# A change to a kernel

A Trainium2 kernel in raw Bass. Each change is traced through the code before it is run; then its result is given, and at the end why.

## The inputs

From the reference program:

~~~python
D_MODEL = 1024
BATCH = 1
SEQ = 512
DEPTH = 2
HEAD_DIM = 64
ROPE_DIMS = HEAD_DIM // 4
ROPE_THETA = 500000.0
Q_BLOCK = 128
CONV_W = 3
CONV_WIDTH = 512
DIFF_HEADS = 4
DIFF_V_DIM = 2 * HEAD_DIM
NSA_HEADS = 8
NSA_GROUPS = 2
NSA_HPG = NSA_HEADS // NSA_GROUPS
CMP_BLOCK = 32
CMP_STRIDE = 16
SEL_BLOCK = 64
SEL_TOPK = 16
N_LOCAL_SEL = 2
WINDOW = 512
PHI_HIDDEN = 128
BRANCH_WIDTH = 512
N_BRANCHES = 3
D_FF = 2816
ALPHA = (2 * DEPTH) ** 0.25
BETA = (8 * DEPTH) ** -0.25
LN_EPS = 1e-5
NEG = -1e30
BIG = 1e30
COL_SIZES = (CONV_WIDTH, CONV_WIDTH, CONV_WIDTH,
             DIFF_HEADS * 2 * HEAD_DIM, DIFF_HEADS * 2 * HEAD_DIM, DIFF_HEADS * DIFF_V_DIM,
             NSA_HEADS * HEAD_DIM, 6 * NSA_GROUPS * HEAD_DIM, N_BRANCHES * NSA_HEADS,
             N_BRANCHES * D_MODEL)
D_IN = sum(COL_SIZES)
SPLIT_POINTS = tuple(int(c) for c in np.cumsum(COL_SIZES)[:-1])
N_MIXERS = 2
N_A_LAYERS = (DEPTH + 1) // 2
N_B_LAYERS = DEPTH // 2
RMS_EPS = 1e-6
def setup_inputs(seed=0):
    out = dict(first_inputs(seed))
    for name, value in second_inputs(seed + 1).items():
        if name != "x":
            out[name + "_2"] = value
    return out
def setup_inputs(seed=0):
    import zlib
    import numpy as np
    out = dict(_drawn_inputs(seed))
    spreads = {}
    factors = {'diff_lambda': 2.957,
     'diff_subln': 6.569,
     'ffn_conv_b': 3.234,
     'a_gate_b_2': 8.0,
     'b_w1_2': 8.0,
     'b_w2_2': 8.0,
     'b_a0_2': 3.055,
     'b_a1_2': 3.023,
     'b_a2_2': 3.154,
     'b_gn_b_2': 8.0,
     'nsa_cmp_pos': 4.416,
     'a_conv_b_2': 3.256,
     'a_b_out_2': 3.48}
    for name, (base, spread) in spreads.items():
        noise = np.random.default_rng([zlib.crc32(name.encode()), seed]).standard_normal(out[name].shape)
        drawn = base * np.exp(spread * noise) if base else spread * noise
        out[name] = __import__('jax').numpy.asarray(drawn.astype(out[name].dtype))
    for name, factor in factors.items():
        out[name] = (out[name] * factor).astype(out[name].dtype)
    return out
~~~

## The kernel

This version passes the check below. Parts that the changes do not touch are left out, as marked.

~~~python
import concourse.bass as bass
from concourse import mybir
from concourse.alu_op_type import AluOpType as ALU
from contextlib import ExitStack
import math
import numpy as np
F32 = mybir.dt.float32
F32R = mybir.dt.float32r
ACT = mybir.ActivationFunctionType
AXX = mybir.AxisListType.X
P = 128
S = 512
D = 1024
# ... lines 14 to 16 left out
HD = 64
# ... lines 18 to 30 left out
CHUNK = 8 * P
# ... lines 32 to 60 left out
for _name, _n in (("ident", P), ("lane", P), ("maskneg", P), ("mean", P), ("cmask", ST * NCMP),
# ... lines 62 to 74 left out
QU = 4
CH = 64
NC = S // CH
RU = NC * KT // QU
U_WO = 3
SUB = 32
# ... lines 81 to 120 left out
for _name, _n in (("mask1", 2 * CH), ("mask2", 2 * CH), ("upper", SUB), ("lower", SUB), ("reset", S), ("ones", P), ("sel", NHR + 30)):
# ... lines 122 to 152 left out
def build(nc, a, out, stop=None):
    ctx = ExitStack()
    with ctx:
# ... lines 156 to 159 left out
        ps = ctx.enter_context(nc.psum_tensor("ps", [P, 8, 512], F32))
# ... lines 161 to 176 left out
        Y, YL = over("Y", 44, 12), over("Y_lo", 44, 12, F32R)
# ... lines 178 to 212 left out
        CST = sb("CST", [P, NCST])
# ... lines 214 to 223 left out
        def cst(name):
            c, n = CCOL[name]
            return CST[:, c:c + n]
# ... lines 227 to 237 left out
        zc = sem("zc")
# ... lines 239 to 289 left out
        MNHF = MNH.bitcast(F32)
        MP = T[:, 0:4, :].rearrange("p k s -> p (k s)").rearrange("p (u h s) -> p u h s", u=2, h=MH)
        SPARE = RHF[:].rearrange("p j (e s) -> p (j e) s", e=2)
        VSGF = VSG[:].rearrange("p t n -> p (t n)")
        CSF = CS[:].rearrange("p t h n -> p (t h n)")
        cos0 = CCOL["cos"][0]
        MIX = [[T[:, n, :] for n in range(KT)], [SPARE[:, n, :] for n in range(KT)]]
        TW, TA_, TG = Y[0:HD, 8, :], Y[HD:P, 8, :], Y[:, 10, :]
        AR = over("AR", 8, 2 * KT).rearrange("p (a n) s -> p a n s", a=2)
        BH, KH, VH = Y[:, 0:KT, :], Z[:, 8:16, :], Z[:, 16:24, :]
        G2W = CST[:, cos0:cos0 + D]
        LEF = LE[:].rearrange("p a b c t -> p (a b c t)")
        STAGE = Y[:, 11, :].rearrange("p (i c h t) -> p i c h t", i=2, c=RC, h=2)
        SOLVE = Z[:, 24:28, :].rearrange("p k s -> p (k s)").rearrange("p (i s t) -> p i s t", i=2, s=SUB)
        DIAG = [t.rearrange("p (e n t) -> p e n t", e=2, n=KT)[:, e]
                for t in (VSGF[:, 0:S], VSGF[:, S:2 * S], LEF[:, 0:S], LEF[:, S:2 * S]) for e in range(2)]
        BLOCKS = [Y[:, 8, i * QU * SUB:(i + 1) * QU * SUB].rearrange("p (q t) -> p q t", q=QU) for i in range(4)]
        ZI = CSF[:, 2 * QU * HD:2 * QU * HD + QU * SUB].rearrange("p (q t) -> p q t", q=QU)
        XT0 = CSF[:, 2 * QU * HD + QU * SUB:3 * QU * HD + QU * SUB]
        PU = RS[:].rearrange("p (a q i) -> p a q i", a=2, q=QU)
        YTOK = [SPARE[:, 6, i * QU * HD:(i + 1) * QU * HD].rearrange("p (q i) -> p q i", q=QU) for i in range(2)]
        YSQ = SPARE[:, 7, 0:QU * HD].rearrange("p (q i) -> p q i", q=QU)
        GN1, GN2, GN3 = [SPARE[:, 7, QU * HD + i * QU:QU * HD + i * QU + QU] for i in range(3)]
        TMP = [RS[:], over("TMP", 72, 1)[:, 0, :]]
        LANES = []
        for L in range(2):
            if L == 0:
                g1, g2, bktok, vtok, xt = Y[:, 11, :], TMP[1], Y[:, 9, :], SOLVE_TMP[:, 0:QU * HD], XT0
            else:
                g1, g2, bktok, vtok, xt = Z[:, 24, :], Z[:, 25, :], Z[:, 26, :], Z[:, 27, 0:QU * HD], Z[:, 27, QU * HD:2 * QU * HD]
            LANES.append(dict(
                g1=g1.rearrange("p (q a t) -> p q a t", q=QU, a=2), g2=g2.rearrange("p (q a t) -> p q a t", q=QU, a=2),
                bktok=bktok.rearrange("p (b a q c) -> p b a q c", b=2, a=2, q=QU // 2),
                vtok=vtok.rearrange("p (q c) -> p q c", q=QU), xt=xt.rearrange("p (q t) -> p q t", q=QU),
                x0=BLOCKS[L], xd=BLOCKS[2 + L],
                sh=CSF[:, L * QU * HD:(L + 1) * QU * HD].rearrange("p (q i) -> p q i", q=QU)))
        ROWS = VSGF[:, 0:P]
        STATE = PAR[:, 0:KT * HD].rearrange("p (n i) -> p n i", n=KT)
# ... lines 328 to 337 stand in the diff
        def cst2(name, i=0, n=None):
            c, m = C2COL[name]
            return CST2[:, c + i:c + (m if n is None else i + n)]
        par2_in = sem("par2_in")
        cst2_in = sem("cst2_in")
        mem_in = sem("mem_in")
        xr2 = sem("xr2")
        t_ready = sem("t_ready")
        rms_sq, rms_var, rms_std, rms_inv, rms_fac = [sem(f"rms_{k}") for k in ("sq", "var", "std", "inv", "fac")]
        mem_y = sem("mem_y")
        out_add, in_add = sem("out_add"), sem("in_add")
        mup_s = sem("mup_s")
        OUT_BANK = {2: 5, 4: 0, 6: 5, 8: 5, 10: 0, 12: 5}
        OUT_AT = {i: at for at, i in enumerate((2, 4, 6, 8, 10, 12))}
        IN_AT = {i: at for at, i in enumerate((0, 3, 5, 9, 11))}
        GB = sb("GB", [P, KT])
        SQ2, QS = [RELU[:, 0, :], RELU[:, 1, :]], RELU[:, 2, :]
        SQX = Z[:, 0:KT, :]
        MSQ = Y[:, 0:4, :].rearrange("p t n -> p (t n)").rearrange("p (k s) -> p k s", k=KT)
        MSUM = Y[:, 4, 0:S2]
        MEM_FACTOR, MEM_FACTOR_T = SOLVE_TMP[:, 0:S2], MS[:, 0, 0:2]
        KEYS1 = Z[:, 24:28, :].rearrange("p k s -> p (k s)").rearrange("p (k s) -> p k s", k=KT)
        keys_moved = sem("keys_moved")
        lru_in = sem("lru_in")
        lru_dve = sem("lru_dve")
        LRU_CONV, LRU_Q, LRU_Y = 0, KT, 2 * KT
        lru_gate = sem("lru_gate")
        lru_rate = sem("lru_rate")
        lru_ea = sem("lru_ea")
        lru_m = sem("lru_m")
        scaled = sem("scaled")
        mq = sem("mq")
        mv = sem("mv")
        m_sc, m_max, m_exp, m_p, m_tr, m_pt, m_o = [sem(f"m_{k}") for k in ("sc", "max", "exp", "p", "tr", "pt", "o")]
        src_hi, src_lo = sem("src_hi"), sem("src_lo")
        mem_hi, mem_lo = sem("mem_hi"), sem("mem_lo")
        mup_r = sem("mup_r")
        mup = sem("mup")
# ... lines 376 to 382 left out
        rw = {k: sem(f"rw_{k}") for k in (
            "lora_a", "g2", "exp", "hat", "gram", "ext", "cut", "out0", "out1", "in", "solved", "back", "diag", "r", "prod", "bonus", "bv", "bias",
            "tr", "tok", "g1", "g1m", "x0", "xd", "xtd", "g2g", "g2m", "z", "zc", "xt1", "xt1c", "sh", "p", "pt", "ut", "utc",
            "kp",
            "y", "yc", "center", "sq", "var", "root", "yn", "yt", "out", "hi", "s")}
        D1 = nc.dram_tensor("diag_in", (KT, RC, 2, P, SUB), F32).ap()
        D2 = nc.dram_tensor("diag_out", (2, RC, KT // 2, 2, P, SUB), F32).ap()
# ... lines 390 to 392 left out
        def _(sp):
            for j in range(RING):
                sp.dma_start(ring[:, j, :], a["weights"][j]).then_inc(landed[j], 16)
                if j < 2:
                    for h in (2 * j, 2 * j + 1):
                        two = slice(2 * h, 2 * h + 2)
                        sp.dma_start(X[:, two, :], a["x"][:, two, :]).then_inc(x_in[h], 16)
            sp.dma_start(CST[:], a["cst"]).then_inc(cst_in, 16)
# ... lines 401 to 411 left out
        def _(pe):
# ... lines 413 to 419 left out
            def warm(bank, n, t=CST):
                for _ in range(n):
                    mm(ps[:, bank, :], cst("mean"), t[:, 0:S], start=True, stop=True)
# ... lines 423 to 466 left out
            def tokens(split, j, part, n, bank=0):
                pe.wait_ge(w_lo, split + 1)
                for t in range(ST):
                    for e in range(2):
                        k, c = 2 * part + e, slice(t * P, t * P + P)
# ... lines 472 to 474 left out
            def shift(l, i):
                pe.wait_ge(ln["dve"], (l * 2 + i) * LN_DVE + LN_FIRST)
                mm(ps[:, 4, :], cst("mean"), X[:, 0, :], start=True, stop=True).then_inc(ln["sums"], 1)
            def by_block(bank, src, start, stop):
                for b in range(ST):
                    ins = mm(ps[b * 32:b * 32 + 32, bank, 0:P], cst("mean")[:, 0:32], src[:, b * P:b * P + P], start=start, stop=stop)
                return ins
            def from_block(bank):
                for b in range(ST):
                    row = cst("ident")[:, b * 32:b * 32 + 1].to_broadcast([P, P])
                    ins = mm(ps[:, bank, b * P:b * P + P], row, RS[:, 0:P], start=True, stop=True)
                return ins
            def sums(l, i):
                at = l * 2 + i
                pe.wait_ge(ln["dve"], at * LN_DVE + LN_SUM)
                mm(ps[:, 4, :], cst("mean"), RS[:], start=True, stop=False)
# ... lines 491 to 493 left out
            def sums_of(l, i, n):
# ... lines 495 to 499 left out
                mm(ps[:, 4, :], cst("mean"), X[:, n, :], start=False, stop=last)
# ... lines 501 to 525 left out
            def turn(l, u, i):
# ... lines 527 to 533 left out
                for kb in range(qi + 1):
                    ins = nc.tensor.transpose(ps[:, 4 + i % 2, kb * P:kb * P + P],
                                              PROB[:, (u % 2) * 4 + m, kb * P:kb * P + P], cst("ident"))
# ... lines 537 to 561 left out
            for l in range(DEPTH):
# ... lines 563 to 568 left out
                first_quad(W0, 0, XH, XL, x_ready, l * 16, 2, (zc, l * C_Z), 1 if l == 0 else RING - 1)
                with pe.Fori(1, Z_DQ // RING) as i:
                    for j in range(RING):
                        pe.wait_ge(zc, l * C_Z + i * RING + (j + 1))
# ... lines 573 to 575 left out
                for q in range(Z_DQ // RING, C_Z // RING):
                    for j in range(RING):
                        pe.wait_ge(zc, l * C_Z + q * RING + (j + 1))
# ... lines 579 to 581 left out
                pe.wait_ge(zc, l * C_Z + C_Z + 4)
# ... lines 583 to 597 left out
                for kv in range(2):
                    ins = nc.tensor.transpose(ps[:, 6, kv * NB:kv * NB + NB], HB[:, kv, :], cst("ident")[0:NB, 0:NB])
# ... lines 600 to 618 left out
                def turn_cs(u, qi):
# ... lines 620 to 622 left out
                    for h in range(NH):
                        ins = nc.tensor.transpose(ps[0:NCMP, 4 + h // 4, (h % 4) * P:(h % 4) * P + P], CS[:, qi, h, :], cst("ident"))
# ... lines 625 to 648 left out
                def turn_diff():
# ... lines 650 to 652 left out
                    for c in range(4):
                        for t in range(ST):
                            ins = nc.tensor.transpose(ps[:, 4 + c, t * P:t * P + P], YB[:, t, c, :], cst("ident"))
# ... lines 656 to 720 left out
            def mem_squares():
                pe.wait_ge(scaled, 4 + KT)
                pe.wait_ge(mem_y, 1)
                mm(ps[:, 5, 0:S2], cst("mean"), MSUM, start=True, stop=True)
                for t in range(2):
                    ins = mm(ps[:, 5, S2 + t:S2 + t + 1], MSUM[:, t * P:t * P + P], cst("mean")[:, 0:1], start=True, stop=True)
# ... lines 727 to 732 left out
            def gemm(first, tiles, hi, lo, free, base, src, bank=0, event=None, before=None, skewed=False, second=None, third=None, lanes=RING - 1, late=None):
# ... lines 734 to 739 left out
                if event is not None:
                    other = (bank + RING) % 8
                    for j in range(RING):
                        if j == 1:
                            pe.wait_ge(in_add, IN_AT[event] + 1)
                            mm(ps[:, other + 3, :], cst("mean"), SQX[:, 0, :], start=True, stop=True).then_inc(rms_var, 1)
# ... lines 746 to 761 left out
            def tail(l):
# ... lines 763 to 766 left out
                def values(c):
                    half, j = c // RING, c % RING
                    pe.wait_ge(w_lo, n_split(B + c + half * C_MQ) + 1)
                    for t in range(2):
                        for e in range(2):
                            k, r = 2 * j + e, slice(e * 512, e * 512 + 512)
# ... lines 773 to 793 left out
                def turned2(qi):
                    pe.wait_ge(m_p, l * ST + qi + 1)
                    for kb in range(2):
                        if 1 <= qi < ST - 1:
                            pe.wait_ge(m_pt, l * 2 * ST + 2 * (qi - 1) + kb + 1)
                        for h in range(MH):
                            ins = nc.tensor.transpose(ps[:, MEM_TURNED[qi] + kb, h * P:h * P + P],
                                                      MP[:, qi % 2, h, kb * P:kb * P + P], cst("ident"))
# ... lines 802 to 871 left out
            for c in range(C_MK):
                if c == 1:
                    rms_spread(6)
                if c == 4:
                    for n in range(KT):
                        pe.wait_ge(rms_sq, 7 * KT + n + 1)
                        ins = mm(ps[:, 0, :], cst("mean"), SQX[:, n, :], start=(n == 0), stop=(n == KT - 1))
# ... lines 879 to 894 left out
            def head_cast(bank, n):
                for b in range(ST):
                    for e in range(2):
                        own = b * 32 + 2 * n + e
                        ins = mm(ps[e * HD:e * HD + HD, bank, b * P:b * P + P], cst("ident")[:, own:own + 1].to_broadcast([P, HD]), ROWS,
# ... lines 900 to 970 left out
            def diagonal_grams(n):
# ... lines 972 to 974 left out
                for c in range(RC):
                    for h in range(2):
                        rows, t = slice(h * HD, h * HD + HD), slice(c * P, c * P + P)
                        ins = mm(ps[:, 6 + (h ^ crossed(n)), t], BH[rows, n, t], AR[rows, 1, n, t], start=True, stop=True)
# ... lines 979 to 1028 left out
            def unit(u):
                c, L = u // 2, u % 2
                return LANES[L], QU * L, slice(c * CH, c * CH + CH), c
            def heads(first=0, end=QU // 2):
                for i in range(first, end):
                    for b in range(2):
                        for h in (0, HD):
                            k = h ^ HD * b
                            yield 2 * b + i, b, i, slice(h, h + HD), slice(k, k + HD)
            def turn_tokens(u):
                B, n0, t, c = unit(u)
                for e, src in enumerate((BH, KH)):
                    for q, b, i, rows, own in heads():
                        ins = mm(TOK_BK[own, b, (e * 2 + i) * HD:(e * 2 + i) * HD + HD], src[rows, n0 + q, t], cst("ident")[rows, rows],
                                 start=True, stop=True)
                for q, b, i, rows, own in heads():
                    ins = mm(TOK_V[own, b, i * HD:i * HD + HD], VH[rows, n0 + q, t], cst("ident")[rows, rows], start=True, stop=True)
                ins.then_inc(rw["tr"], 1)
            def grams(src, u, dst):
                B, n0, t, c = unit(u)
                for q, b, i, rows, own in heads():
                    ins = mm(dst[own, b, i * 2 * CH:i * 2 * CH + 2 * CH].rearrange("p (a t) -> p a t", a=2), src[rows, n0 + q, t],
                             AR[rows, :, n0 + q, t], start=True, stop=True)
                return ins
            def decay_grams(u):
                if u >= 3:
                    pe.wait_ge(rw["out"], u - 2)
                grams(BH, u, DECAY).then_inc(rw["g1"], 1)
# ... lines 1057 to 1059 left out
            def blocks_below(u):
                B, n0, t, c = unit(u)
                pe.wait_ge(rw["g1m"], u + 1)
                pe.wait_ge(rw["x0"], u + 1)
                for q in range(QU):
                    for b in (0, HD):
                        ins = mm(BELOW[b + SUB:b + HD, q * SUB:q * SUB + SUB], B["g1"][b:b + SUB, q, 1, SUB:HD],
                                 B["x0"][b:b + SUB, q, :], start=True, stop=True)
                ins.then_inc(rw["z"], 1)
            def inverse(u):
                B, n0, t, c = unit(u)
                pe.wait_ge(rw["xd"], u + 1)
                pe.wait_ge(rw["zc"], u + 1)
                for q in range(QU):
                    for b in (0, HD):
                        ins = mm(OFF[b:b + SUB, q * SUB:q * SUB + SUB], ZI[b + SUB:b + HD, q, :],
                                 B["xd"][b + SUB:b + HD, q, :], start=True, stop=True)
                ins.then_inc(rw["xt1"], 1)
            def key_parts(u):
                B, n0, t, c = unit(u)
                pe.wait_ge(rw["g2m"], u + 1)
                pe.wait_ge(rw["yc"], u)
                for a, dst in ((1, RIGHT), (0, OUTP)):
                    for q, b, i, rows, own in heads():
                        ins = mm(dst[own, b, i * HD:i * HD + HD], B["g2"][own, q, a, :], B["vtok"][own, q, :],
                                 start=(i == 0), stop=False)
                ins.then_inc(rw["kp"], 1)
            def state_parts(u):
                B, n0, t, c = unit(u)
                pe.wait_ge(rw["kp"], u + 1)
                if c >= 1:
                    pe.wait_ge(rw["sh"], u - 1)
                for q, b, i, rows, own in heads():
                    mm(RIGHT[own, b, i * HD:i * HD + HD], AR[rows, 1, n0 + q, t], B["sh"][rows, q, :], start=False,
                       stop=(i == QU // 2 - 1))
                for q, b, i, rows, own in heads():
                    ins = mm(OUTP[own, b, i * HD:i * HD + HD], AR[rows, 0, n0 + q, t], B["sh"][rows, q, :], start=False, stop=False)
                ins.then_inc(rw["p"], 1)
            def solution(u):
                B, n0, t, c = unit(u)
                pe.wait_ge(rw["xt1c"], u + 1)
                pe.wait_ge(rw["xtd"], u + 1)
                pe.wait_ge(rw["pt"], u + 1)
                for q, b, i, rows, own in heads():
                    ins = mm(SOL[own, b, i * HD:i * HD + HD], B["xt"][own, q, :], PU[own, 0, q, :], start=True, stop=True)
                ins.then_inc(rw["ut"], 1)
            def outputs(u):
                B, n0, t, c = unit(u)
                pe.wait_ge(rw["utc"], u + 1)
                for q, b, i, rows, own in heads():
                    ins = mm(OUTP[own, b, i * HD:i * HD + HD], B["g1"][own, q, 0, :], PU[own, 1, q, :], start=False, stop=(i == QU // 2 - 1))
                ins.then_inc(rw["y"], 1)
                if c < NC - 1:
                    for pair in (0, 1):
                        for q, b, i, rows, own in heads(pair, pair + 1):
                            mm(NEXT[rows, b, i * HD:i * HD + HD], B["bktok"][own, b, 0, i, :], PU[own, 1, q, :], start=True, stop=False)
                        for q, b, i, rows, own in heads(pair, pair + 1):
                            ins = mm(NEXT[rows, b, i * HD:i * HD + HD], B["bktok"][own, b, 1, i, :], B["vtok"][own, q, :], start=False, stop=True)
                    ins.then_inc(rw["s"], 1)
            def turn_output(u):
# ... lines 1120 to 1133 stand in the diff
            warm(7, 2, CST2)
            blocks_below(0)
            key_grams(0)
            inverse(0)
            key_parts(0)
# ... lines 1139 to 1146 stand in the diff
                if after:
                    decay_grams(u + 1)
                outputs(u)
                if after:
# ... lines 1151 to 1161 stand in the diff
                 late=lambda: pe.wait_ge(rw["out"], RU - 1))
            rms_out(8)
            tail(1)
        @block.scalar
        def _(act):
            av = nc.scalar.activation
            def round_chunk(quad, j):
                act.wait_ge(landed[j], quad * 16 + 16)
                av(RH[:, j, :], ring[:, j, :], ACT.Copy).then_inc(w_hi, 1)
            def ahead(quad, j, end=None):
                if end is None or quad * RING + j + 3 < end:
                    round_chunk(quad + (j + 3) // RING, (j + 3) % RING)
            def last_slot(quad):
                round_chunk(quad, RING - 1)
            def round_run(quad, before):
                act.wait_ge(used, before)
                for j in range(RING - 1):
                    round_chunk(quad, j)
            def squared(l, i, n):
                at = l * 2 + i
                if n == KT - 3:
                    av(JUNK[:], cst("eps"), ACT.Sqrt)
                act.wait_ge(ln["xc"], at * KT + n + 1)
                if n >= 2:
                    act.wait_ge(ln["qadd"], at * (KT - 3) + max(1, n - 2))
                av(SQ[n % 2], X[:, n, :], ACT.Square).then_inc(ln["act"], 1)
            def layer_norm(l, i, bias, following):
                s, at = ln, l * 2 + i
                slot = following * RING - 1
                act.wait_ge(s["sums"], at * LN_SUMS + LN_MEAN)
                av(SQ[KT % 2][:, 0:P], ps[:, 7, 0:P], ACT.Square).then_inc(s["act"], 1)
                ahead(slot // RING, slot % RING)
                act.wait_ge(s["dve"], at * LN_DVE + LN_VAR)
                av(RS[:, 0:P], QSUM[:, 0:P], ACT.Sqrt, bias=cst("eps")).then_inc(s["act"], 1)
                last_slot(following)
                if at == 2 * DEPTH - 1:
                    act.wait_ge(par2_in, 16)
                    for n in range(KT):
# ... lines 1200 to 1210 left out
            act.sem_inc(zc, 4)
# ... lines 1212 to 1227 left out
            for l in range(DEPTH):
# ... lines 1229 to 1231 left out
                for j in range(RING):
# ... lines 1233 to 1235 left out
                    av(Z[:, j, :], ps[:, j, :], ACT.Copy).then_inc(zc, 1)
                def pairs(g):
                    first, r0, parts = ROPE_GROUPS[g]
                    act.wait_ge(zc, l * C_Z + 4 + Z_DQ + (g + 1) * RING)
# ... lines 1240 to 1251 left out
                with act.Fori(1, Z_DQ // RING) as i:
                    for j in range(RING):
                        act.wait_ge(used, C + i * RING + (j + 1))
                        ahead(Q + i, j)
                        av(Z[:, bass.ds(i * RING + j, 1), :], ps[:, j:j + 1, :], ACT.Copy).then_inc(zc, 1)
                for g in range(len(ROPE_GROUPS)):
                    q, first = Z_DQ // RING + g, ROPE_GROUPS[g][0]
                    for j in range(RING):
                        act.wait_ge(used, C + q * RING + (j + 1))
                        ahead(Q + q, j)
                        av(Z[:, first + j, :], ps[:, j, :], ACT.Copy).then_inc(zc, 1)
# ... lines 1263 to 1301 left out
                def gate(g):
                    act.wait_ge(used, C + B_MERGE + g + 1)
                    av(GATES[g], ps[:, 7, :], ACT.Tanh, scale=0.5).then_inc(sg, 1)
                    ahead(Q + (B_MERGE + g) // RING, g % RING)
                for m in range(4):
                    exps(0, m)
                for u in range(NU):
# ... lines 1309 to 1327 left out
                    gate(u)
# ... lines 1329 to 1339 left out
                    if u == U_SEL + 8:
                        act.wait_ge(yb_step, l * 7 + 5)
                        av(MS[:, 1, :], MS[:, 0, :], ACT.Sqrt, bias=cst("eps"), scale=1.0 / P).then_inc(yb_step, 1)
# ... lines 1343 to 1448 left out
            def tail(l):
# ... lines 1450 to 1508 left out
                for h in range(2):
                    U = B + B_MFF + h * (C_HUP + C_HDN)
                    def up_squares(i, *tiles):
                        for j in tiles:
                            act.wait_ge(mup_r, i * RING + (4 + l * F2T + h * HALF + j + 1))
                            t = bass.ds(i * RING + j, 1) if h else slice(i * RING + j, i * RING + j + 1)
# ... lines 1515 to 1630 left out
            av(G2W, ring[:, 3, :], ACT.Copy).then_inc(rw["g2"], 1)
# ... lines 1632 to 1636 left out
            av(TG, ps[:, 6, :], ACT.Sigmoid).then_inc(la, 1)
# ... lines 1638 to 1662 left out
            def diagonal(n):
# ... lines 1664 to 1666 left out
                for h in range(2):
                    for b in range(P // SUB):
                        rows = slice(b * SUB, b * SUB + SUB)
                        ins = av(STAGE[rows, n % 2, :, h, :], ps[rows, 6 + h, :].rearrange("p (c t) -> p c t", c=RC)[:, :, rows], ACT.Copy)
# ... lines 1671 to 1675 left out
            def solve_in(i):
                for j in range(2):
                    act.wait_ge(rw[f"out{j}"], (i + 1) * KT // 4 * 16)
                for c in range(RC):
                    act.dma_start(SOLVE[c * P // RC:(c + 1) * P // RC, i].rearrange("p s t -> p (s t)"),
                                  D1[4 * i:4 * i + 4, c].rearrange("n h (b s) t -> n (h b) (s t)", b=P // SUB)).then_inc(rw["in"], 16)
# ... lines 1682 to 1685 left out
                if n + 4 < KT:
                    exps(n + 4)
                diagonal(n)
                if n == 3:
                    solve_in(0)
            act.wait_ge(rw["in"], RC * 16)
            solve_in(1)
            def solved(i):
                act.wait_ge(rw["solved"], i + 1)
                act.dma_start(D2[i].rearrange("c n h (b s) t -> (c n h b) (s t)", b=P // SUB),
                              SOLVE[:, i].rearrange("p s t -> p (s t)")).then_inc(rw["back"], 16)
            def diagonals(i):
                act.wait_ge(rw["back"], 16 * i + 16)
                if i:
                    act.wait_ge(rw["diag"], 2 * NC * 16)
                for c in range(NC):
                    for h in range(2):
                        act.dma_start(DIAG[c][h * HD:h * HD + HD, QU * i:QU * i + QU, :],
                                      D2[i, c // 2, :, h, c % 2 * CH:c % 2 * CH + CH].rearrange("n p t -> p n t")).then_inc(rw["diag"], 16)
            def bias(n):
                act.wait_ge(rw["bv"], n + 1)
                av(N[:, n, :], N[:, n, :], ACT.Identity, bias=par2("gn_b", n, 1)).then_inc(rw["bias"], 1)
            solved(0)
            diagonals(0)
            av(JUNK[:], par2("rms_eps"), ACT.Sqrt)
            for n in range(4):
                bias(n)
            solved(1)
            diagonals(1)
            def unit(u):
                c, L = u // 2, u % 2
                return LANES[L], QU * L, slice(c * CH, c * CH + CH)
            def tokens_copied(u):
                B, n0, t = unit(u)
                act.wait_ge(rw["tr"], u + 1)
                av(B["bktok"].rearrange("p b a q c -> p b (a q c)"), TOK_BK, ACT.Copy)
                av(B["vtok"].rearrange("p (b q) c -> p b (q c)", b=2), TOK_V, ACT.Copy).then_inc(rw["tok"], 1)
# ... lines 1723 to 1732 stand in the diff
                x = OFF.rearrange("p (q j) -> p q j", q=QU)
                for b in (0, HD):
                    ins = av(B["xt"][b:b + SUB, :, SUB:HD], x[b:b + SUB], ACT.Copy)
                ins.then_inc(rw["xt1c"], 1)
            def right_copied(u):
                B, n0, t = unit(u)
                act.wait_ge(rw["p"], u + 1)
                av(PU[:, 0].rearrange("p (b q) i -> p b (q i)", b=2), RIGHT, ACT.Copy).then_inc(rw["pt"], 1)
            def solution_copied(u):
                B, n0, t = unit(u)
                act.wait_ge(rw["ut"], u + 1)
                av(PU[:, 1].rearrange("p (b q) i -> p b (q i)", b=2), SOL, ACT.Copy).then_inc(rw["utc"], 1)
            def output_copied(u):
                B, n0, t = unit(u)
                act.wait_ge(rw["y"], u + 1)
                av(YTOK[u % 2].rearrange("p (b q) i -> p b (q i)", b=2), OUTP, ACT.Copy).then_inc(rw["yc"], 1)
            def output_squared(u):
                act.wait_ge(rw["center"], u + 1)
                av(YSQ, YTOK[u % 2], ACT.Square).then_inc(rw["sq"], 1)
            def output_root(u):
                act.wait_ge(rw["var"], u + 1)
                av(GN3, GN2, ACT.Sqrt, bias=par2("gn_eps"), scale=1.0 / HD).then_inc(rw["root"], 1)
            def output_high(u):
                B, n0, t = unit(u)
                act.wait_ge(rw["out"], u + 1)
                ins = av(AH[:, n0:n0 + QU, t], BH[:, n0:n0 + QU, t], ACT.Copy)
                if u < 2 * (NC - 1):
                    ins.then_inc(rw["hi"], 1)
                else:
                    ins.then_inc(src_hi, QU)
            tokens_copied(0)
            below_copied(0)
            inverse_copied(0)
            for u in range(RU):
                after = u + 1 < RU
# ... lines 1768 to 1778 stand in the diff
                if U_WO <= u < U_WO + RING - 1:
                    round_chunk(B_RWO // RING, u - U_WO)
                output_copied(u)
                if after:
                    below_copied(u + 1)
                if u >= 2:
                    output_high(u - 2)
                if after:
                    inverse_copied(u + 1)
            output_high(RU - 2)
            output_squared(RU - 1)
            output_root(RU - 1)
            output_high(RU - 1)
            last_slot(B_RWO // RING)
            act.dma_start(MK, D3).then_inc(keys_moved, 16)
            av(MNH, MN, ACT.Copy).then_inc(mem_hi, 1)
            out_tiles(B_RWO, 8, gain(1, 1))
            root(8, 5, P)
            tail(1)
        @block.vector
        def _(dve):
            v = nc.vector
            tt, ts, stt = v.tensor_tensor, v.tensor_scalar, v.scalar_tensor_tensor
            def remainder(lo, whole, hi, done, each=1):
                tt(lo, whole, hi, ALU.subtract).then_inc(done, each)
            def layer_norm(l, i, gain, bias, done, each):
                s, at = ln, l * 2 + i
                def less(*tiles):
                    for n in tiles:
                        tt(X[:, n, :], X[:, n, :], ps[:, 4, :], ALU.subtract)
                def low(n):
                    if at == 2 * DEPTH - 1:
                        dve.wait_ge(src_hi, HI0 + SRC["lru_in"] + n + 1)
                        stt(NL[:, n, :], X[:, n, :], par2("ln", n, 1), XHF[:, n, :], ALU.mult, ALU.subtract).then_inc(src_lo, 1)
                    else:
                        dve.wait_ge(s["hi"], at * KT + n + 1)
                        stt(XL[:, n, :], X[:, n, :], par(bias, n, 1), XHF[:, n, :], ALU.add, ALU.subtract).then_inc(done, each)
# ... lines 1816 to 1877 left out
            def maxima(l, u):
                W = (UNITS[u][1] + 1) * P
                dve.wait_ge(at_sc, l * NU + u + 1)
                for i in range(2):
                    two = slice(2 * i, 2 * i + 2)
# ... lines 1883 to 1925 left out
            v.tensor_copy(MASK[:, 0:P], cst("ident"))
            v.tensor_copy(MASK[:, P:2 * P], cst("maskneg")).then_inc(const_r, 1)
            for l in range(DEPTH):
# ... lines 1929 to 1937 left out
                dve.wait_ge(zc, l * C_Z + 4 + Z_DQ)
# ... lines 1939 to 1952 left out
                def turn(g):
                    first, r0, parts = ROPE_GROUPS[g]
                    dve.wait_ge(rot[g % 2], (l * 2 + g // 2 + 1) * 64)
                    for a, b in parts:
                        pair, z = PAIR[g % 2][:, a:b, :], Z[:, first + a:first + b, :]
                        table = lambda name: cst(name).unsqueeze(1).to_broadcast([P, b - a, S])
# ... lines 1959 to 1965 left out
                for kv in range(2):
                    for half in range(2):
                        p0 = PCOL["pos"][0] + kv * CMP_BLOCK + half * CMP_STRIDE
                        for g in range(NG):
                            for odd in range(2):
                                r = slice(odd * HD, odd * HD + HD)
# ... lines 1972 to 1990 left out
                cm = cst("cmask").rearrange("p (t n) -> p t n", t=ST)
                cv = cst("cvalid").rearrange("p (t n) -> p t n", t=ST)
# ... lines 1993 to 2150 left out
            def tail(l):
# ... lines 2152 to 2180 left out
                for h in range(2):
                    U = B + B_MFF + h * (C_HUP + C_HDN)
                    def up(i, bank):
                        for j in range(RING):
                            dve.wait_ge(used, i * RING + (U + j + 1))
                            stt(RELU[:, j, :], ps[:, bank + j, :], 0.0, RS[:], ALU.max, ALU.mult).then_inc(mup_r, 1)
                            t = bass.ds(i * RING + j, 1) if h else slice(i * RING + j, i * RING + j + 1)
# ... lines 2188 to 2327 left out
            def decay(n):
# ... lines 2329 to 2333 left out
                v.tensor_copy(MID[:, 0:2, n, :], t4[:, :, CH // 2 - 1].unsqueeze(1).to_broadcast([P, 2, NC]))
                tt(MID[:, 2, n, :], t4[:, :, CH - 1], t4[:, :, CH // 2 - 1], ALU.subtract)
                tt(N[:, n, :].rearrange("p (c t) -> p c t", c=NC), t4, t4[:, :, CH // 2 - 1:CH // 2].to_broadcast([P, NC, CH]),
# ... lines 2337 to 2343 left out
            for n in range(KT):
# ... lines 2345 to 2356 left out
                stt(a4[:, :, 1:CH], a4[:, :, 1:CH], -1.0, e4[:, :, 0:CH - 1], ALU.mult, ALU.mult)
# ... lines 2358 to 2370 left out
            def solve(i, first, end):
                m = SOLVE[:, i]
                for s in range(first, end):
                    if s == 0:
                        v.memset(m.rearrange("p s t -> p (s t)")[:, ::SUB + 1], 1.0)
                        dve.drain()
                    rows, cols = SUB - 1 - s, s + 1
                    t = SOLVE_TMP[:, 0:rows * cols].rearrange("p (t r) -> p t r", t=rows)
                    tt(t, m[:, s, s + 1:SUB].unsqueeze(2).to_broadcast([P, rows, cols]),
                       m[:, s, 0:cols].unsqueeze(1).to_broadcast([P, rows, cols]), ALU.mult)
                    dve.drain()
                    ins = tt(m[:, s + 1:SUB, 0:cols], m[:, s + 1:SUB, 0:cols], t, ALU.add)
                    if s == SUB - 2:
# ... lines 2384 to 2387 left out
            solve(0, 0, SUB - 1)
            for n in range(KT):
# ... lines 2390 to 2394 left out
                solve(1, 6 * n, min(6 * n + 6, SUB - 1))
            bonus_value(KT - 2)
            bonus_value(KT - 1)
            def unit(u):
                c, L = u // 2, u % 2
                return LANES[L], QU * L, slice(c * CH, c * CH + CH), c
            def masked(u, src, ready, mask, dst, done):
                B, n0, t, c = unit(u)
                dve.wait_ge(rw[ready], u + 1)
                m = cst2(mask).unsqueeze(1).to_broadcast([P, QU, 2 * CH]).rearrange("p (b q) x -> p b q x", b=2)
                tt(B[dst].rearrange("p (b q) a t -> p b q (a t)", b=2), src.rearrange("p b (q x) -> p b q x", q=2), m, ALU.mult).then_inc(rw[done], 1)
            def blocks_turned(u):
                B, n0, t, c = unit(u)
                dve.wait_ge(rw["x0"], u + 1)
                if u >= 2:
                    dve.wait_ge(rw["xt1"], u - 1)
                    dve.wait_ge(rw["xtd"], u - 1)
                v.transpose(B["xd"].rearrange("p q t -> p (q t)"), B["x0"].rearrange("p q t -> p (q t)")).then_inc(rw["xd"], 1)
            def per_head(t):
                return t.unsqueeze(2).to_broadcast([P, QU, HD])
            def centered(u):
                y = YTOK[u % 2]
                dve.wait_ge(rw["yc"], u + 1)
                v.tensor_reduce(GN1, y, AXX, ALU.add)
                dve.drain()
                stt(y, per_head(GN1), -1.0 / HD, y, ALU.mult, ALU.add).then_inc(rw["center"], 1)
# ... lines 2421 to 2423 left out
            def normed(u):
                y = YTOK[u % 2]
                dve.wait_ge(rw["root"], u + 1)
                v.reciprocal(GN3, GN3)
                dve.drain()
                tt(y, y, per_head(GN3), ALU.mult).then_inc(rw["yn"], 1)
            def gated(u):
                B, n0, t, c = unit(u)
                dve.wait_ge(rw["bias"], n0 + QU)
                dve.wait_ge(rw["yt"], u + 1)
                y, g = [x.rearrange("p b (q t) -> p b q t", q=2) for x in turned_at(u)]
                out = BH[:, n0:n0 + QU, t]
                four = out.rearrange("p (b q) t -> p b q t", b=2)
                tt(four, y, par2("gn_g", n0, QU).unsqueeze(2).to_broadcast([P, QU, CH]).rearrange("p (b q) t -> p b q t", b=2), ALU.mult)
                dve.drain()
                tt(out, out, N[:, n0:n0 + QU, t], ALU.add)
                dve.drain()
                tt(four, four, g, ALU.mult).then_inc(rw["out"], 1)
            def output_low(u):
                B, n0, t, c = unit(u)
                if c < NC - 1:
                    dve.wait_ge(rw["hi"], u + 1)
                else:
                    dve.wait_ge(src_hi, HI0 + SRC["rwo"] + n0 + QU)
                ins = tt(YL[:, n0:n0 + QU, t], BH[:, n0:n0 + QU, t], XHF[:, n0:n0 + QU, t], ALU.subtract)
                if c == NC - 1:
                    ins.then_inc(src_lo, QU)
            def state(u):
                B, n0, t, c = unit(u)
                dve.wait_ge(rw["s"], u + 1)
                st = STATE[:, n0:n0 + QU, :]
                tt(st.rearrange("p (b q) i -> p b q i", b=2), NEXT.rearrange("p b (q i) -> p b q i", q=2),
                   B["sh"].rearrange("p (b q) i -> p b q i", b=2), ALU.add)
                dve.drain()
                tt(B["sh"], st, MID[:, 2, n0:n0 + QU, c:c + 1].to_broadcast([P, QU, HD]), ALU.mult).then_inc(rw["sh"], 1)
            tt(MID[:, 2, :, 0:NC - 1], MID[:, 2, :, 0:NC - 1], MID[:, 1, :, 1:NC], ALU.mult)
            masked(0, DECAY, "g1", "mask1", "g1", "g1m")
            blocks_turned(0)
            masked(0, KEY, "g2g", "mask2", "g2", "g2m")
# ... lines 2463 to 2476 stand in the diff
                    masked(u + 1, DECAY, "g1", "mask1", "g1", "g1m")
                if u >= 1:
                    normed(u - 1)
                if u < 2 * (NC - 1):
                    state(u)
                if after:
# ... lines 2483 to 2488 stand in the diff
            gated(RU - 2)
            centered(RU - 1)
            output_low(RU - 2)
            variance(RU - 1)
            normed(RU - 1)
            gated(RU - 1)
            output_low(RU - 1)
            mem_low(1)
            squares(8)
            tail(1)
        @block.gpsimd
        def _(pool):
            def remainder(split, j):
                pool.wait_ge(w_hi, split + 1)
                nc.gpsimd.tensor_tensor(RL[:, j, :], ring[:, j, :], RH[:, j, :].bitcast(F32), ALU.subtract).then_inc(w_lo, 1)
            def remainders(split, quads):
                with pool.Fori(0, quads) as i:
                    for j in range(RING):
                        remainder(split + i * RING + j, j)
            for l in range(DEPTH):
                W0 = l * SPL
                remainders(W0, B_DV0 // RING)
                remainder(W0 + n_split(B_DV0), B_DV0 % RING)
                for c in range(B_DV, B_MERGE):
                    remainder(W0 + n_split(c), c % RING)
                remainders(W0 + n_split(B_MERGE), (CPL - B_MERGE) // RING)
            for first, n in SPLIT_RUNS[:2]:
                remainders(n_split(first), n // RING)
            for n in range(KT):
                pool.wait_ge(rw["ext"], n + 1)
                d = STAGE[:, n % 2].rearrange("p c h t -> p (c h) t")
                nc.gpsimd.tensor_tensor(d, d, cst2("upper").unsqueeze(1).to_broadcast([P, 2 * RC, SUB]), ALU.mult).then_inc(rw["cut"], 1)
            pool.wait_ge(rw["hat"], KT)
            for L in range(2):
                nc.gpsimd.memset(LANES[L]["sh"], 0.0)
            for u in range(RU):
                B, c, n0 = LANES[u % 2], u // 2, QU * (u % 2)
                if u < 2:
# ... lines 2527 to 2530 left out
                nc.gpsimd.tensor_tensor(B["x0"], DIAG[c][:, n0:n0 + QU, :], cst2("lower").unsqueeze(1).to_broadcast([P, QU, SUB]),
                                        ALU.mult).then_inc(rw["x0"], 1)
                pool.wait_ge(rw["xd"], u + 1)
                if u < 2:
                    if u == 0:
                        pool.wait_ge(rw["r"], KT)
                    for b in (0, HD):
                        nc.gpsimd.memset(B["xt"][b + SUB:b + HD, :, 0:SUB], 0.0)
# ... lines 2539 to 2541 left out
                for b in range(P // SUB):
                    rows, at = slice(b * SUB, b * SUB + SUB), b % 2 * SUB
                    ins = nc.gpsimd.tensor_copy(B["xt"][rows, :, at:at + SUB], B["xd"][rows])
# ... lines 2545 to 2598 left out
def second_weights(i):
    lin = lambda w: _chunks(_blocks(w, KT))
    zeros = lambda n: np.zeros((n, P, CHUNK), np.float32)
    def rows(w):
        return [_rows(w[:, h * 512:h * 512 + 512]) for h in range(2)]
    def tail(l):
# ... lines 2605 to 2607 left out
        first, second = rows(kv[:, D:])
        return [first, lin(i["c_w_q_2"][l]), second, lin(i["c_w_o_2"][l]),
                up[:HALF], down[0], up[HALF:], down[1]]
    gate = i["a_gate_w_2"][0].reshape(2, 2, 2, 2, P, 2, P).transpose(1, 0, 4, 2, 5, 3, 6).reshape(4, P, CHUNK)
    keys = [lin(i["c_w_kv_2"][l][:, :D]) for l in range(2)]
    out = [lin(i["a_w_in_2"][0]), gate, keys[0], lin(i["a_w_out_2"][0]), *tail(0), keys[1]]
# ... lines 2614 to 2630 left out
def second_constants():
# ... lines 2632 to 2634 left out
    b, t = np.arange(SUB)[None], np.arange(CH)[None]
    part = {
        "mask1": np.concatenate([r % CH <= t, np.ones((P, CH))], axis=1), "mask2": np.concatenate([r % CH <= t, r % CH < t], axis=1),
        "upper": r % SUB < b, "lower": r % SUB >= b, "reset": np.tile((np.arange(S) % CH != 0)[None], (P, 1)),
# ... lines 2639 to 2642 left out
def constants():
# ... lines 2644 to 2656 left out
    part = {
        "ident": np.eye(P, dtype=f), "lane": np.zeros((P, P), f), "maskneg": np.where(k[None, :] > k[:, None], f(NEG), f(0)),
# ... lines 2659 to 2662 left out
def kernel(**inputs):
# ... lines 2664 to 2667 left out
    arrays = {
# ... lines 2669 to 2671 left out
        "cst": constants(), "par2": second_params(i), "cst2": second_constants(),
# ... lines 2673 to 2680 left out
~~~

## The check

Each version is built for the chip and then run in the instruction-level simulator with its race detector on. The run must end, and the outputs must be finite and agree with the reference within bounds. A version can fail by a data race, a semaphore race, a deadlock, NaN or inf, wrong values, a read of memory that it has not written, or a refusal by the build. The simulator fills memory that was never written with NaN and refuses most reads of bytes that still belong to an earlier tile.

## Change 1, to the kernel above

~~~diff
--- before.py
+++ after.py
@@ -328,10 +328,12 @@
         def twin(first, lo, hi):
             return ps[:, first:first + 2, lo:hi]
         TOK_BK, TOK_V, KEY = twin(0, 0, 2 * P), twin(0, 2 * P, 3 * P), twin(0, 0, 2 * P)
-        DECAY, BELOW, OFF = twin(2, 0, 2 * P), ps[:, 2, 3 * P:4 * P], ps[:, 3, 3 * P:4 * P]
+        DECAY, BELOW, OFF = twin(2, 0, 2 * P), ps[:, 2, 3 * P:4 * P], ps[:, 2, 2 * P:3 * P]
         RIGHT, SOL, NEXT, OUTP = twin(4, 0, P), twin(4, P, 2 * P), twin(4, 2 * P, 3 * P), twin(6, 0, P)
         def turned_at(u):
-            return (twin(4, 2 * P, 3 * P), twin(4, 3 * P, 4 * P)) if u == RU - 1 else (twin(2, 0, P), twin(2, P, 2 * P))
+            if u == RU - 1:
+                return twin(4, 2 * P, 3 * P), twin(4, 3 * P, 4 * P)
+            return twin(2, 0, P), ps[:, 3, 2 * P:4 * P].rearrange("p (b x) -> p b x", b=2)
         def par2(name, i=0, n=None):
             c, m = P2COL[name]
             return PAR2[:, c + i:c + (m if n is None else i + n)]
@@ -1120,14 +1122,19 @@
                 B, n0, t, c = unit(u)
                 pe.wait_ge(rw["yn"], u + 1)
                 pe.wait_ge(rw["xt1c"], min(u + 3, RU))
-                TURNED, GATED = turned_at(u)
+                TURNED = turned_at(u)[0]
                 for q, b, i, rows, own in heads():
-                    mm(TURNED[rows, b, i * HD:i * HD + HD], YTOK[u % 2][own, q, :], cst("ident")[own, own], start=True, stop=True)
+                    ins = mm(TURNED[rows, b, i * HD:i * HD + HD], YTOK[u % 2][own, q, :], cst("ident")[own, own], start=True, stop=True)
+                ins.then_inc(rw["yt"], 1)
+            def gate(u):
+                B, n0, t, c = unit(u)
+                GATED = turned_at(u)[1]
+                if u >= 1:
+                    pe.wait_ge(rw["out"], u)
                 for q in range(QU):
                     for h in (0, HD):
-                        ins = mm(GATED[h:h + HD, q // 2, q % 2 * CH:q % 2 * CH + CH], G2W[:, (n0 + q) * P + h:(n0 + q) * P + h + HD], TG[:, t],
-                                 start=True, stop=True)
-                ins.then_inc(rw["yt"], 1)
+                        mm(GATED[h:h + HD, q // 2, q % 2 * CH:q % 2 * CH + CH], G2W[:, (n0 + q) * P + h:(n0 + q) * P + h + HD], TG[:, t],
+                           start=True, stop=True)
             pe.wait_ge(rw["r"], KT)
             turn_tokens(0)
             decay_grams(0)
@@ -1139,8 +1146,6 @@
             for u in range(RU):
                 after = u + 1 < RU
                 state_parts(u)
-                if u >= 2:
-                    turn_output(u - 2)
                 if after:
                     turn_tokens(u + 1)
                 solution(u)
@@ -1151,11 +1156,16 @@
                     blocks_below(u + 1)
                     key_grams(u + 1)
                     inverse(u + 1)
+                if u >= 1:
+                    gate(u - 1)
+                if after:
                     key_parts(u + 1)
-            turn_output(RU - 2)
+                if u >= 1:
+                    turn_output(u - 1)
             pe.wait_ge(rw["yc"], RU - 1)
             warm(0, 2)
             def last_turned():
+                gate(RU - 1)
                 turn_output(RU - 1)
                 warm(6, 2)
             gemm(B_RWO, C_RWO, AH, YL, t_ready, 32, SRC["rwo"], before=(QU, last_turned), skewed=True,
@@ -1723,10 +1733,7 @@
             def below_copied(u):
                 B, n0, t = unit(u)
                 act.wait_ge(rw["z"], u + 1)
-                for b in (0, HD):
-                    rows = slice(b + SUB, b + HD)
-                    ins = av(ZI[rows].rearrange("p q j -> p (q j)"), BELOW[rows], ACT.Copy)
-                ins.then_inc(rw["zc"], 1)
+                av(ZI.rearrange("p q j -> p (q j)"), BELOW, ACT.Copy).then_inc(rw["zc"], 1)
             def inverse_copied(u):
                 B, n0, t = unit(u)
                 act.wait_ge(rw["xt1"], u + 1)
@@ -1768,11 +1775,11 @@
                 right_copied(u)
                 if u >= 1:
                     output_squared(u - 1)
-                if after:
-                    tokens_copied(u + 1)
                 solution_copied(u)
                 if u >= 1:
                     output_root(u - 1)
+                if after:
+                    tokens_copied(u + 1)
                 if u in (1, 2):
                     bias(2 * u + 2)
                     bias(2 * u + 3)
@@ -2463,14 +2470,12 @@
             blocks_turned(1)
             for u in range(RU):
                 after = u + 1 < RU
-                if u >= 1:
-                    centered(u - 1)
-                if u + 2 < RU:
-                    blocks_turned(u + 2)
                 if u >= 2:
                     gated(u - 2)
                 if u >= 1:
                     variance(u - 1)
+                if u + 2 < RU:
+                    blocks_turned(u + 2)
                 if after:
                     if u == 0:
                         dve.wait_ge(rw["back"], 32)
@@ -2483,6 +2488,8 @@
                     masked(u + 1, KEY, "g2g", "mask2", "g2", "g2m")
                 if u >= 2:
                     output_low(u - 2)
+                if after:
+                    centered(u)
                 if U_WO <= u < U_WO + RING - 1:
                     dve.wait_ge(w_hi, n_split(B_RWO) + u - U_WO + 1)
                     tt(RL[:, u - U_WO, :], ring[:, u - U_WO, :], RH[:, u - U_WO, :].bitcast(F32), ALU.subtract).then_inc(w_lo, 1)
~~~

### Trace

1. Hunks in order.
   - Aliases: OFF moves from bank 3 cols 384:512 to bank 2 cols 256:384. GATED for u<RU-1 moves from banks 2-3 cols 128:256 to bank 3 cols 256:512.
   - PE `turn_output` is split; `gate(u)` is new and waits `rw["out"]`. `yt` is now incremented on the TURNED matmuls.
   - PE loop: `turn_output(u-2)` leaves; `gate(u-1)` and `turn_output(u-1)` enter. The tail call `turn_output(RU-2)` goes, and `last_turned` gains `gate(RU-1)`.
   - ACT `below_copied`: one copy over 128 partitions of BELOW into ZI.
   - ACT loop: `tokens_copied(u+1)` goes after `solution_copied` and `output_root`.
   - DVE loop: `centered(u-1)` at the top becomes `centered(u)` near the end, and `blocks_turned(u+2)` goes after `variance`.

2. PSUM map of banks 2 and 3. DECAY holds 0:256 of both and TURNED 0:128 of both (an old overlap). OFF holds bank 2 256:384, BELOW bank 2 384:512, GATED bank 3 256:512. The only byte overlap is DECAY with TURNED. The GATED view is `"p (b x) -> p b x"` with x=128, the shape that `gated` splits with `q=2`. The matmul output `[h:h+HD, q//2, q%2*CH:...]` stays in one bank. `gated` reads one PSUM input per `tt`, which is legal.

3. OFF now shares bank 2 with BELOW. Can `inverse(u+1)` write bank 2 while ACT reads BELOW? `inverse` waits `rw["zc"] >= u+2`, and that increment sits on the whole copy. Between `blocks_below` and that wait only `key_grams` runs, and it writes banks 0-1. Can PE write bank 2 while ACT reads OFF(u+1)? The next bank 2 writes are `turn_output(u-1)`, which waits `xt1c >= min((u-1)+3,RU)` = u+2, and `decay_grams(u+2)`, which follows `solution(u+1)` waiting `xt1c >= u+2`. `gate(u-1)` runs in that window but writes bank 3 only. This is what the move of OFF buys.

4. Does `gate(u-1)` collide with DVE in bank 3? DVE reads of bank 3 are `masked(u+1, DECAY)` and `gated(u-2)`. The first finished before `blocks_below(u+1)` passed `g1m >= u+2`. The second makes `out` = u-1, and `gate(u-1)` waits exactly `out >= u-1`. At u=1, `gate(0)` has no out wait and no earlier GATED reader exists. Middle u=7: `gate(6)` waits out 6, set by `gated(5)`. Last in loop, u=15: `gate(14)` waits 14, set by `gated(13)`.

5. Is TURNED(u-1) overwritten by a later DECAY before `gated(u-1)`? `decay_grams(u+2)` waits `out >= u`, which is `gated(u-1)`. The guard `if u >= 3` fits the first case: `turn_output(0)` runs at the end of iteration 1, and `decay_grams(3)` waits out 1. `decay_grams(2)` comes before any TURNED write. The line still suits the earlier turning.
   `yt` is on the last TURNED matmul while GATED was written earlier on PE. The Trainium skill's TensorE page says MATMULs start and complete in program order, so `yt` covers GATED too.

6. ACT against DVE in bank 2: `gated(u-2)` waits `yt >= u-1`, from `turn_output(u-2)`, which itself waited `xt1c >= u+1`; the read of OFF(u) is over. OFF(u+1) does not exist until after `decay_grams(u+1)`, which waited on that gated. DVE's DECAY read ends before `z` can be incremented. No overlap.

7. `below_copied` now reads BELOW rows 0:32 and 64:96. `blocks_below` writes rows 32:64 and 96:128 only. Are the other rows ever written? Bank 2 is written over all partitions and 512 columns by the earlier GEMMs (`av(Z[:, j, :], ps[:, j, :], ...)` reads them whole), so the bytes hold stale finite numbers. A `start=True` clears bits, not data, by the Trainium skill's PSUM page. The stale rows land in ZI rows 0:32 and 64:96; `inverse` reads only `ZI[b + SUB:b + HD]`. ZI is CSF 512:640; lane `sh` buffers are 0:512 and XT0 is 640:896, so nothing live on the printed lines is clobbered. The previous ZI reader, `inverse(u)`, is over because ACT passed `xt1` in `inverse_copied(u)`.

8. `tokens_copied(u+1)` runs later. Could `key_grams(u+1)` overwrite TOK_BK (banks 0-1) before the copy? Formerly `utc` also implied the token copy; now it does not. The waits in `key_grams` are on lines left out (1057 to 1059), so the deciding wait is not shown. Three hidden lines leave room for a def, one wait and the `g2g` matmuls, and `tok` is incremented with no other printed consumer. The verdict does not rest on a missing wait. Buffer reuse: the lane's `bktok`/`vtok` were last read by `outputs(u-1)`, before `turn_tokens(u+1)` on PE, and ACT waits `tr >= u+2`.

9. YTOK, YSQ and the GN columns. `turn_output(u-1)` reads YTOK[(u-1)%2]; its next writer is `output_copied(u+1)`, which waits `y >= u+2`, after that PE read. `output_squared(u-1)` waits `center >= u`; `centered(u-1)` now ends DVE iteration u-1, after `variance(u-2)`, the last printed use of YSQ's chain. `output_root(u-1)` writes GN3 after `var`, which follows `normed(u-2)` on DVE. `centered` runs for 0..RU-2 in the loop, then RU-1 after it: once each.

10. Deadlock, middle trip u.
    - DVE `gated(u-2)` needs `yt` u-1 from PE iteration u-1, which needs `yn` u-1 (`normed(u-2)`, DVE iteration u-1) and `xt1c` u+1 (ACT iteration u-1).
    - `variance(u-1)` needs ACT `output_squared(u-1)`, behind `right_copied(u)`, which needs `state_parts(u)`; its `sh` u-1 comes from `state(u-2)`.
    - `masked(u+1, DECAY)` needs `decay_grams(u+1)`, whose `out` u-1 was just given.
    - `normed(u-1)` needs `output_root(u-1)`, behind `solution_copied(u)`, behind PE `solution(u)`: no later DVE work.
    - `centered(u)` needs `yc` u+1: ACT passes root, tokens (`tr` already issued) and `outputs(u)`, which needs only `utc`.
    - `output_low(u-2)` needs `hi`, behind `below_copied(u+1)`, whose `z` needs `g1m`, given earlier in the same DVE trip.
    - PE `turn_output(u-1)` needs `yn` u, given.

    No cycle. At u=0 none of the u-1 calls runs; `centered(0)` needs `outputs(0)`, which is free. `blocks_turned(u+2)` needs `xt1` and `xtd` u+1, from PE iteration u-1 and Pool trip u; Pool's own reuse waits are partly left out, but `gated(u-2)` and `variance(u-1)` depend only on `xd` values from earlier trips.
    Bias: `gated(0)` in trip 2 needs 4, given before the loop; `gated(1)` in trip 3 needs 8, given by ACT trips 1 and 2.

11. Banks 4 and 5. `key_parts(u+1)` writes RIGHT while DVE might read NEXT in `state(u)`: its `g2m` comes from a `masked` after `state(u)`. At the end, `gate(RU-1)` writes banks 4-5 cols 384:512 after `out >= RU-1`. ACT's SOL read ended at `utc` RU, waited in `outputs`. `warm(6, 2)` follows `yn >= RU`, so OUTP has been copied. `warm(0, 2)` writes bank 0 after `key_parts(RU-1)` saw `g2m`. GEMM writes to banks 2-3 versus `gated(RU-2)` have `late` waiting `out >= RU-1`, and the source tiles also depend on it; the body is left out. Accumulation groups open across the new calls lie in banks 4-7, while `gate(u-1)` and `turn_output(u-1)` touch only 2-3, so no live bits are cleared.

12. Weighing. No printed line yields a fault. The riskiest new access is `gate(u-1)` writing bank 3 early, closed by `pe.wait_ge(rw["out"], u)` and the separation from OFF; next is the full-height BELOW read, closed by the `ZI[b + SUB:b + HD]` operand. The remaining doubts are the hidden `key_grams` wait and any name clash with PE's new `gate`. A pass is expected.

Verdict before the run: it passes the check (chance of passing: 85 in 100).

### Result

The version passed the check. It also gave the right result on a Trainium2 chip.

## Why change 1 passed

A near version failed with a data race:

~~~text
PsumBankConflict: PSUM bank conflict (core 0): PE WRITE(ps) and the earlier DVE READ(ps) both use PSUM bank 3, partitions 0-31, and nothing orders them: the earlier instruction is DVE instruction #2409 and engine PE is only synchronized with DVE instructions through #2406.
Prior Instruction I-24061 : DVE TensorTensor out=[dt.float32@Y_55_set+2432:[[6144, 128], [512, 4], [1, 64]]] in=[dt.float32@Y_55_set+2432:[[6144, 128], [512, 4], [1, 64]], dt.float32@ps_set+1792:[[4096, 128], [1, 256]]] op=AluOpType.mult  update:S[rw_out]++1
[cut]
~~~

From that version to this one:

~~~diff
--- before.py
+++ after.py
@@ -1130,4 +1130,6 @@
                 B, n0, t, c = unit(u)
                 GATED = turned_at(u)[1]
+                if u >= 1:
+                    pe.wait_ge(rw["out"], u)
                 for q in range(QU):
                     for h in (0, HD):
~~~

The place most easily broken is bank 3 on the last loop trip. `gate(u - 1)` writes GATED there, and `gated(u-2)` reads it in `tt(four, four, g, ALU.mult).then_inc(rw["out"], 1)`.

For u from 2 to 14, `decay_grams(u + 1)` has already waited `rw["out"]` at u-1 on PE. At u=15 `after` is false, so that call is skipped. The only remaining order before `gate(14)` is its own `pe.wait_ge(rw["out"], u)`, value 14, which `gated(13)` sets. The `yn` wait of `turn_output(14)` comes later.

The near version lacks that wait. Its message names DVE #2409, reading `ps_set+1792` (3*512+256, GATED in bank 3) with `update:S[rw_out]++1`. The output `Y_55_set+2432` is 4*512+384: n0=4, c=6, hence unit 13. PE was synchronized only through #2406. The writer is printed only as `PE WRITE(ps)`, so `gate(14)` is the likely one.

The deciding rule comes from the message: two engines' accesses to one PSUM bank and quadrant must be ordered. The Trainium skill's PSUM page says the same of the chip, where such a collision raises an error and can corrupt reads.

ACT stays out of bank 3 because OFF moved to bank 2, where `turn_output` waits `xt1c`.

The trace in hindsight. The forecast was right. Step 4 decided it: it tested `gate(u-1)` against `gated(u-2)` in bank 3, recounted u=15 as `gate(14)` waiting 14 set by `gated(13)`, and step 12 named that wait as the closing line. It did not notice that `decay_grams(u + 1)` covers trips 2 to 14, so the wait decides only at u=15.



Step 8 rested on the left-out lines of `key_grams`, step 10 partly on left-out Pool waits, and step 11 on the left-out `gemm` body. The simulator pass settles these for the checker, and also the doubt about the name `gate`. The chip's right result shows that no harm appeared there in the reported run.

To carry over. When a PSUM-writing call is moved or split off in a software-pipelined loop, check its wait against the other engine's last read of that bank on the final trip, where calls under `if after:` no longer supply the order.
